# A change to a kernel

A Trainium2 kernel in raw Bass. Each change is traced through the code before it is run; then its result is given, and at the end why.

## The inputs

From the reference program:

~~~python
D_MODEL = 1024
BATCH = 1
SEQ = 1024
DEPTH = 1
GRID_W = 64
CTX_LEN = 256
MLSTM_HEADS = 4
MLSTM_DH = 128
MLSTM_W = MLSTM_HEADS * MLSTM_DH
MLSTM_CHUNK = 64
QK_CONV = 3
N_GATES = 4 * MLSTM_HEADS
ATTN_HEADS = 8
KV_HEADS = 2
ATTN_DH = 64
ATTN_W = ATTN_HEADS * ATTN_DH
KV_W = KV_HEADS * ATTN_DH
GQA_GROUP = ATTN_HEADS // KV_HEADS
WINDOW = 128
ATTN_BLOCK = 128
ROPE_BASE = 10000.0
ROPE_AXIS_PAIRS = ATTN_DH // 4
MIX_W = MLSTM_W + ATTN_W
IN_SPLITS = (2 * MLSTM_W, 3 * MLSTM_W, 4 * MLSTM_W, 4 * MLSTM_W + N_GATES,
             4 * MLSTM_W + N_GATES + ATTN_W, 4 * MLSTM_W + N_GATES + ATTN_W + KV_W)
IN_COLS = 4 * MLSTM_W + N_GATES + ATTN_W + 2 * KV_W
D_FF = 2816
FFN_CONV = 3
EPS = 1e-6
POOL_WINDOWS = (2, 4, 8, 16)
POOL_GROUP = D_MODEL // 8
POOL_WIDTH = len(POOL_WINDOWS) * POOL_GROUP
DIL_PAIRS = ((128, 1), (512, 4), (2048, 16))
DIL_HEADS_PER_GROUP = 4
DIL_HEADS = len(DIL_PAIRS) * DIL_HEADS_PER_GROUP
DIL_HEAD_DIM = 64
REL_BUCKETS = 32
def setup_inputs(seed=0):
    out = dict(first_inputs(seed))
    for name, value in second_inputs(seed + 1).items():
        if name != "x":
            out[name + "_2"] = value
    return out
def setup_inputs(seed=0):
    import zlib
    import numpy as np
    out = dict(_drawn_inputs(seed))
    spreads = {}
    factors = {'ctx': 2.746,
     'norm_mix': 8.0,
     'norm_ffn': 7.132,
     'qk_conv_b': 64.0,
     'mlstm_norm': 8.0,
     'attn_sink': 8.0,
     'ffn_conv_b': 8.0,
     'attn_norm_g_2': 4.157,
     'pool_scale_2': 6.547,
     's5_a_re_2': 64.0,
     's5_a_im_2': 28.352,
     's5_log_dt_2': 30.144,
     's5_b_re_2': 40.448,
     's5_b_im_2': 39.688,
     's5_c_re_2': 40.776,
     's5_c_im_2': 39.776,
     'ffn_norm_g_2': 13.094,
     'final_norm_g_2': 8.019,
     'rel_bias_2': 3.092}
    for name, (base, spread) in spreads.items():
        noise = np.random.default_rng([zlib.crc32(name.encode()), seed]).standard_normal(out[name].shape)
        drawn = base * np.exp(spread * noise) if base else spread * noise
        out[name] = jnp.asarray(drawn.astype(out[name].dtype))
    for name, factor in factors.items():
        out[name] = (out[name] * factor).astype(out[name].dtype)
    return out
~~~

## The kernel

This version passes the check below. Parts that the changes do not touch are left out, as marked.

~~~python
from contextlib import ExitStack
import numpy as np
import concourse.bass as bass
from concourse import mybir
F32 = mybir.dt.float32
F32R = mybir.dt.float32r
ALU = mybir.AluOpType
ACT = mybir.ActivationFunctionType
AX = mybir.AxisListType
P = 128
D = 1024
DK = D // P
T = 1024
TC = 256
TA = T + TC
NB = T // P
# ... lines 17 to 35 left out
        self.sem, self.base = sem, 0
class Chain:
    def __init__(self, sem):
        self.sem, self.eng, self.base, self.n = sem, None, 0, 0
# ... lines 40 to 61 left out
        self.ps = ctx.enter_context(nc.psum_tensor("ps", [P, 8, BANK], F32))
# ... lines 63 to 70 left out
    def sem(self, name):
        sem = self.nc.alloc_semaphore(name=name)
        if not self.lasting:
            self.stage_sems.append(sem)
        return sem
# ... lines 76 to 79 left out
    def sb(self, name, shape, ctx=None, dtype=F32):
        self.names[name] = self.names.get(name, 0) + 1
        if self.names[name] > 1:
            name = f"{name}_{self.names[name]}"
        return (ctx or self.ctx).enter_context(self.nc.sbuf_tensor(name, shape, dtype))
# ... lines 85 to 189 left out
def build(nc, io):
    with ExitStack() as ctx:
# ... lines 192 to 196 left out
        ident, ones = c.sb("ident", [P, P]), c.sb("ones", [P, P])
# ... lines 198 to 204 left out
        x_saved = nc.dram_tensor("x_saved0", (P, DK, T), F32, kind="Internal").ap()
        mix_saved = nc.dram_tensor("mix_saved", (P, DK, T), F32, kind="Internal").ap()
        with ExitStack() as s1:
# ... lines 208 to 218 left out
            with ExitStack() as s2:
                mixT = mlstm(c, io, gates, ahead, late, xT, ident, mix_saved, ada, x_saved, s2)
# ... lines 221 to 241 left out
def opening(c, io, xT, ident, ones, ada, gains, gainx, h, h_hi, h_lo, x_saved, s5):
# ... lines 243 to 246 left out
    with ExitStack() as tmp:
# ... lines 248 to 265 left out
        vec_loaded, vec_turned, vec_ready, sc_ready, cleared, picked, dt_ready = (
            c.sem("op_" + n) for n in ("vec_loaded", "vec_turned", "vec", "sc", "cleared", "picked", "dt"))
        row_loaded, saved, wa_loaded = ([c.sem(f"op_{n}{s}") for s in range(count)] for n, count in (("rows", 4), ("saved", 2), ("wa", 5)))
        rooted, inverted, raw_turned, raw_dve, raw_act, n_turned, n_dve, n_act, squared = (
            c.sem("op_" + n) for n in ("root", "inverse", "raw", "raw_dve", "raw_act", "n", "n_dve", "n_act", "squared"))
# ... lines 271 to 285 left out
        with nc.Block() as block:
# ... lines 287 to 327 left out
            def _(pe):
# ... lines 329 to 354 left out
                def turn(g):
                    pe.wait_ge(row_copied, g + 1)
                    if g == 0:
                        pe.wait_ge(picked, 1)
                        pe.wait_ge(vec_ready, 1)
                    if g == EARLY:
                        pe.wait_ge(ada_early, 1)
                    for m in range(WC // P):
                        last = nc.tensor.matmul(acc[:, (WC // P) * g + m, :], ada_rows[:, g % 2, m * P:(m + 1) * P], pick[:, :], start=True, stop=True)
                    last.then_inc(turned, 1)
                def mod(g):
                    if g:
                        turn(g - 1)
                    else:
                        pe.wait_ge(sc_ready, 1)
# ... lines 370 to 389 left out
            def _(dve):
# ... lines 391 to 394 left out
                def constants():
# ... lines 396 to 398 left out
                    nc.vector.tensor_copy(vec_rows[32:48, 2, :].rearrange("q (g s) -> q g s", g=2),
                                          dt_rows[32:48, :].unsqueeze(2).to_broadcast([16, 2, 64])).then_inc(dt_ready, 1)
# ... lines 401 to 404 left out
                def inverse(b):
                    dve.wait_ge(rooted, b + 1)
                    step(nc.vector.reciprocal(rs[:, b:b + 1], ss[:, b:b + 1]))
                    if b >= 2:
                        dve.wait_ge(n_turned, b - 1)
                    nc.vector.tensor_scalar(diag[:, b % 2, :], ident[:, :], rs[:, b:b + 1], None, ALU.mult).then_inc(inverted, 1)
# ... lines 411 to 431 left out
                for b in range(LAST):
# ... lines 433 to 439 left out
                    if b < NBA:
                        inverse(b)
# ... lines 442 to 452 left out
            def _(act):
# ... lines 454 to 463 left out
                def conditioned():
                    act.wait_ge(vec_ready, 1)
                    act.wait_ge(cleared, 1)
                    nc.scalar.activation(sc[:, :, 0:2], c.vec[:, 0, 48:64].rearrange("p (j k) -> p k j", j=2), ACT.Silu).then_inc(sc_ready, 1)
# ... lines 468 to 510 left out
                for b in range(NBA, LAST):
                    for i in range(2):
                        mod_row(2 * b + i)
                        for k in range(4 * (b - NBA) + 2 * i, 4 * (b - NBA) + 2 * i + 2):
                            if k >= 2:
                                modulate(k, 0, T, 0)
                            modulate(k, T, TC, 1)
# ... lines 518 to 543 left out
class TileStream:
    def __init__(self, c, name, jobs, hi, lo, bank, bufs, per=3):
        self.per, self.products = per, 3 * DK // per
        self.c, self.jobs, self.hi, self.lo, self.bank = c, jobs, hi, lo, bank
# ... lines 548 to 554 left out
        for i, (loads, chunks, put, turn) in enumerate(jobs):
# ... lines 556 to 624 left out
    def pe(self, pe):
        nc, ps = self.c.nc, self.c.ps
        for slot in range(self.slots):
# ... lines 628 to 641 left out
            if j == self.per - 1 and q - 1 in self.turn_no:
                self.turn(pe, q - 1)
            yield
    def turn(self, pe, q):
        i, ci, at, size = self.chunks[q]
        bank, ident, stage, place = self.jobs[i][3]
        pe.wait_ge(self.emptied[q % 2], q // 2 + 1)
        if self.turn_no[q]:
            pe.wait_ge(self.taken, self.turn_no[q])
        for b in range(size // P):
            last = self.c.nc.tensor.transpose(self.c.ps[:, bank, b * P:(b + 1) * P], stage[:, at + b * P:at + (b + 1) * P], ident[:, :])
        last.then_inc(self.turned, 1)
# ... lines 654 to 686 left out
def attention(c, io, h_hi, h_lo, scratch, ident, mix_saved, bufs, gates):
    nc = c.nc
    w_in = io["w_in"][0].rearrange("(k p) n -> p k n", p=P)
    with ExitStack() as tmp:
        flat = scratch[:, :, :].rearrange("p k t -> p (k t)")
        qT = flat[:, 0:4 * T].rearrange("p (g t) -> p g t", g=4)
        kT = flat[:, 4 * T:4 * T + 2 * TA].rearrange("p (g t) -> p g t", g=KVH)
        va = flat[:, 4 * T + 2 * TA:4 * T + 3 * TA].rearrange("p (b e) -> p b e", e=P)
        mixT = c.sb("mixT", [P, DK, T], tmp)
        W = 3 * P
        stage = c.sb("stage", [P, TA], tmp)
        rope, swap = c.sb("rope", [P, 2, T], tmp), c.sb("swap", [P, P], tmp)
        mask, sink = c.sb("band", [P, W], tmp), c.sb("sink", [P, AH], tmp)
# ... lines 700 to 713 stand in the diff
            def put(eng, ci, at, size, acc):
                if m:
                    eng.wait_ge(roped, m)
                if m == 1:
                    eng.wait_ge(st_.turned, 3)
                if m == 0 and ci == 2:
                    c.act.on(nc.scalar)(nc.scalar.mul(kT[0:64, 0, T:TA], acc[0:64], 0.125))
                    return nc.scalar.mul(kT[64:128, 1, T:TA], acc[64:128], 0.125)
                dst = stage[:, at:at + size]
                return eng.tensor_copy(dst, acc) if eng is nc.vector else eng.copy(dst, acc)
# ... lines 724 to 728 left out
        def values_take(eng, b, n, acc):
            return eng.tensor_copy(va[:, b:b + n, :], acc) if eng is nc.vector else eng.copy(va[:, b:b + n, :], acc)
        def gate_put(m):
            def put(eng, ci, at, size, acc):
                dst = mixT[:, m, at:at + size]
# ... lines 734 to 757 left out
        def side_pe(pe):
            def rotate(m):
# ... lines 760 to 764 left out
                if units_before(m):
                    pe.wait_ge(band_read, units_before(m))
# ... lines 767 to 769 left out
            def scores(u):
# ... lines 771 to 775 left out
                if u:
                    pe.wait_ge(band_read, u)
                    pe.wait_ge(ctx_read, u)
                if u >= 2:
                    pe.wait_ge(t_c0, u - 1)
                if u >= 3:
                    pe.wait_ge(y_out, u - 2)
# ... lines 783 to 786 left out
                for h, r in enumerate(part):
                    last = nc.tensor.matmul(c.ps[:, C + h, 0:TC], q[h], kT[r, g // 2, T:TA], start=True, stop=True)
                last.then_inc(sc_ready, 1)
            def tile_at(x):
                return (TR + x // 4, (x % 4) * P) if x < 8 else (C, TC + (x - 8) * P)
            def turn(u):
                lo, hi, off = band(units[u][0])
                nk = (hi - lo) // P + 2
                pe.wait_ge(exp_ready, u + 1)
                if u:
                    pe.wait_ge(t_dve, u)
                    pe.wait_ge(t_act, u)
                if u == 0:
                    st_.wait_job(pe, 1)
                    pe.wait_ge(st_.taken, 3)
                if u + 1 < N:
                    pe.wait_ge(ctx_read, u + 2)
                for x in range(2 * nk):
                    bank, at = tile_at(x)
                    last = nc.tensor.transpose(c.ps[:, bank, at:at + P], lg[:, u % 2, x // nk, (x % nk) * P:(x % nk + 1) * P], ident[:, :])
                last.then_inc(t_ready, 1)
            def outputs(u):
                n, g = units[u]
                lo, hi, off = band(n)
                nk = (hi - lo) // P + 2
                pe.wait_ge(t_dve, u + 1)
                pe.wait_ge(t_act, u + 1)
                if u + 2 < N:
# ... lines 815 to 831 stand in the diff
                elif kind == "s" and u < N:
# ... lines 833 to 843 stand in the diff
            def rotate(m):
                dve.wait_ge(swapped, m + 1)
                sw = c.ps[:, A:A + 2, :].rearrange("p b t -> p (b t)")
                for lo, hi, dst, s in ([(0, P, qT[:, m - 1, :], 1.0)] if m else
                                       [(0, 64, kT[0:64, 0, 0:T], 0.125), (64, P, kT[64:128, 1, 0:T], 0.125)]):
                    step(nc.vector.scalar_tensor_tensor(dst, sw[lo:hi, :], s, rope[lo:hi, 1, :], ALU.mult, ALU.mult))
                    step(nc.vector.scalar_tensor_tensor(stage[lo:hi, 0:T], stage[lo:hi, 0:T], s, rope[lo:hi, 0, :], ALU.mult, ALU.mult))
                    step(nc.vector.tensor_tensor(dst, dst, stage[lo:hi, 0:T], ALU.add))
                dve.nop().then_inc(roped, 1)
            def top(u):
# ... lines 854 to 858 left out
                dve.wait_ge(sc_ready, u + 1)
                if u >= 2:
                    dve.wait_ge(t_ready, u - 1)
                step(nc.vector.tensor_tensor(lg[:, s, :, 0:bw], c.ps[:, A:A + 2, 0:bw],
                                             mask[:, off:off + bw].unsqueeze(1).to_broadcast([P, 2, bw]), ALU.add))
                dve.nop().then_inc(band_read, 1)
                step(nc.vector.tensor_copy(lg[:, s, :, bw + TC], sink[:, 2 * g:2 * g + 2]))
                dve.wait_ge(ctx_read, u + 1)
                step(nc.vector.tensor_reduce(st[:, u % 4, 0, :], lg[:, s, :, 0:bw + TC + 1], AX.X, ALU.max))
                step(nc.vector.tensor_scalar(st[:, u % 4, 0, :], st[:, u % 4, 0, :], -1.0, None, ALU.mult))
                dve.nop().then_inc(max_ready, 1)
            def turned(u):
                dve.wait_ge(t_ready, u + 1)
# ... lines 872 to 886 stand in the diff
                elif kind == "s" and u < N:
                    top(u)
# ... lines 889 to 894 stand in the diff
            step = c.act.on(act)
            def context(u):
                lo, hi, off = band(units[u][0])
                bw, s = hi - lo, u % 2
                act.wait_ge(sc_ready, u + 1)
                if u >= 2:
                    act.wait_ge(t_ready, u - 1)
                nc.scalar.copy(lg[:, s, :, bw:bw + TC], c.ps[:, C:C + 2, 0:TC]).then_inc(ctx_read, 1)
            def exps(u):
                lo, hi, off = band(units[u][0])
# ... lines 905 to 911 stand in the diff
                last.then_inc(exp_ready, 1)
            def turned(u):
                nk = (band(units[u][0])[1] - band(units[u][0])[0]) // P + 2
                act.wait_ge(t_ready, u + 1)
                if u >= 2:
                    act.wait_ge(pv_ready, u - 1)
                to = pt[:, u % 2].rearrange("p h x q -> p (h x q)")
                if nk == 5:
                    nc.scalar.copy(to[:, 2 * BANK:2 * BANK + 2 * P], c.ps[:, C, TC:TC + 2 * P]).then_inc(t_c0, 1)
# ... lines 921 to 930 stand in the diff
                nc.scalar.activation(mixT[:, 2 * x:2 * x + 2, :], mixT[:, 2 * x:2 * x + 2, :], ACT.Sigmoid).then_inc(gated, 1)
            for kind, u in plan:
                if kind == "s":
                    if u < N:
                        context(u)
                    if u == 0:
                        exps(0)
                elif kind == "o":
                    if u + 2 < N:
# ... lines 940 to 946 stand in the diff
                        gate(GATED[u])
                yield
            gate(1)
        def side_sp(sp):
            for kind, u in plan:
                if kind == "rope" and u == 0:
                    sp.dma_start(swap[:, :], io["k_swap"]).then_inc(consts, 16)
                    sp.dma_start(rope[:, :, :], io["k_rope"]).then_inc(consts, 16)
                    sp.dma_start(mask[:, :], io["k_band"]).then_inc(consts, 16)
                    sp.dma_start(sink[:, :], bass.AP(io["attn_sink"].tensor, 0, [[0, P], [1, AH]])).then_inc(consts, 16)
                if kind == "rope" and u == 1:
# ... lines 958 to 961 left out
                if kind == "t" and u and u % NB == 0:
                    g = u // NB - 1
                    sp.wait_ge(y_out, NB * (g + 1))
                    sp.dma_start(mix_saved[:, 4 + g, :], mixT[:, 4 + g, :]).then_inc(mix_stored, 16)
                yield
            for x in range(2):
                sp.wait_ge(gated, x + 1)
                for m in (2 * x, 2 * x + 1):
                    sp.dma_start(mix_saved[:, m, :], mixT[:, m, :]).then_inc(mix_stored, 16)
        first = [0, 1] + order[1:order.index(1)] + order[order.index(1) + 1:]
        with nc.Block() as block:
            @block.sync
            def _(sp):
# ... lines 975 to 978 left out
                sp.wait_ge(mix_stored, 16 * 8)
# ... lines 980 to 998 left out
def mlstm(c, io, st, ahead, late, xT, ident, mix_saved, ada, x_saved, s2):
    nc = c.nc
    R = 32 + MH
# ... lines 1002 to 1012 left out
    with ExitStack() as tmp:
        PADW = TA + 3
        pad = c.sb("pad", [P, PADW], tmp)
        li, lf, C = (c.sb("gate_" + n, [R, TA], tmp) for n in ("i", "f", "c"))
        gb = c.sb("gb", [R, 2], tmp)
        zero = c.sb("zero", [R, P], tmp)
        small = c.sb("small", [R, 4, NBA], tmp)
        fall = c.sb("fall", [R, NBA], tmp)
# ... lines 1021 to 1024 left out
        def gate_put(eng, ci, at, size, acc):
            eng.wait_ge(cleared, 2)
            chain = c.dve.on(eng) if eng is nc.vector else c.act.on(eng)
            for x, (d, dst) in enumerate(((0, li), (0, lf), (1, li), (1, lf))):
                if ci == 2:
                    to = slice(0, TC)
                elif d:
                    to = slice(TA - at - size, TA - at)
                else:
                    to = slice(TC + at, TC + at + size)
# ... lines 1035 to 1063 left out
        st.jobs[0][2] = gate_put
# ... lines 1065 to 1095 left out
        spans = [(slice(T, TA), slice(0, TC)), (slice(0, T), slice(TC, TA))]
        natural = ((slice(T, TA), slice(0, TC)), (slice(0, T), slice(TC, TA)))
        def gates_dve(dve):
# ... lines 1099 to 1108 left out
            step(nc.vector.scalar_tensor_tensor(lf[:, :], lf[:, :], 0.0, C[:, :], ALU.min, ALU.subtract))
# ... lines 1110 to 1118 left out
            for b in range(NBA):
                cut = slice(b * P, (b + 1) * P)
                step(nc.vector.tensor_tensor_scan(C[:, cut], zero[:, :], li[:, cut], NEG, ALU.add, ALU.max))
# ... lines 1122 to 1125 left out
            step(nc.vector.tensor_tensor(small[:, 1, :], blk(C)[:, :, P - 1], small[:, 0, :], ALU.add))
# ... lines 1127 to 1131 left out
            before = small[:, 2, 1:NBA - 1].unsqueeze(2).to_broadcast([R, NB, P])
            step(nc.vector.tensor_tensor(blk(C)[:, 2:NBA, :], blk(C)[:, 2:NBA, :], before, ALU.max))
            yield
            step(nc.vector.tensor_tensor(lf[:, TC:TA], lf[:, TC:TA], C[:, TC:TA], ALU.add))
            yield
            for d in range(2):
                step(nc.vector.tensor_scalar(flat[64 + 32 * d:64 + 32 * d + MH, at + TA + 1:at + TA + 1 + T], rev(lf[rows_of(d), TC:TA], d), -1.0, 88.0, ALU.mult, ALU.min))
                yield
            step(nc.vector.tensor_tensor(blk(lf)[:, 2:NBA, :], before, blk(C)[:, 2:NBA, :], ALU.subtract))
            yield
            for d in range(2):
                step(nc.vector.tensor_copy(carry[rows_of(d), :], rev(lf[rows_of(d), TC:TA], d)))
                yield
                step(nc.vector.tensor_scalar(negC[rows_of(d), :], rev(C[rows_of(d), TC:TA], d), -1.0, None, ALU.mult))
# ... lines 1146 to 1153 left out
            step(nc.vector.tensor_tensor(blk(li), blk(li), small[:, 1, :].unsqueeze(2).to_broadcast([R, NBA, P]), ALU.add))
            yield
            for d in range(2):
                for nat_s, proc_s in natural:
                    step(nc.vector.tensor_copy(C[rows_of(d), nat_s], rev(li[rows_of(d), proc_s], d)))
# ... lines 1159 to 1170 left out
        def gates_act(act):
            step = c.act.on(act)
            act.wait_ge(soft_wanted, 1)
            step(nc.scalar.activation(C[:, :], lf[:, :], ACT.Abs))
            step(nc.scalar.activation(C[:, :], C[:, :], ACT.Exp, scale=-1.0))
            step(nc.scalar.activation(C[:, :], C[:, :], ACT.Ln, bias=1.0))
# ... lines 1177 to 1192 left out
        def gates_pe(pe):
# ... lines 1194 to 1203 left out
            for b in range(NBA):
                for w, src in enumerate((lf, C)):
# ... lines 1206 to 1245 left out
    mixT = mlstm_chunks(c, late, qkT, v, negC, carry, keyw, floor, decay, sel, c.vec[:, 0, 116:120], ident, mix_saved)
# ... lines 1247 to 1254 left out
    def __init__(self, load, split, bank, early, vector=None):
        self.load, self.split, self.bank, self.early, self.vector = load, split, bank, early, vector
# ... lines 1257 to 1278 left out
def product_norm(c, name, w, k_tiles, src, x, gate, first, bufs, h, gain, shift=None, outer=None, save=None, other=None, ahead=None, in_place=False, kept=None, lead=None, follow=None):
    nc = c.nc
    K, R, DEFER = k_tiles, 5, 4
# ... lines 1282 to 1356 left out
    def scalar(act):
        step = c.act.on(act)
# ... lines 1359 to 1364 left out
        def inverse(half):
            mean = c.ps[:, late[-1] if half == 0 else mean_bank, :]
            act.wait_ge(mean_ready, half + 1)
            if half == 0:
                act.wait_ge(added, 1)
            else:
                act.wait_ge(squared, 2 * DK)
            nc.scalar.activation(r1(half), mean, ACT.Ln, scale=1.0 / D, bias=c.eps[:, 0:1]).then_inc(mean_read, 1)
            act.wait_ge(mean_read, (half + 1) if outer is None else 3 * half + 1)
            if outer is not None:
                step(nc.scalar.activation(root(half), r1(half), ACT.Exp, scale=-1.0))
                act.nop().then_inc(mean_read, 1)
            nc.scalar.activation(r1(half), r1(half), ACT.Exp, scale=-0.5).then_inc(r_ready, 1)
            if outer is not None:
                act.wait_ge(mean_read, 3 * half + 3)
                step(nc.scalar.activation(r12(half), root(half), ACT.Ln, scale=1.0 / D, bias=c.eps[:, 0:1]))
                act.wait_ge(r_ready, 2 * half + 1)
                nc.scalar.activation(r12(half), r12(half), ACT.Exp, scale=-0.5).then_inc(r_ready, 1)
# ... lines 1383 to 1408 left out
    def vector(dve):
        step = c.dve.on(dve)
# ... lines 1411 to 1438 left out
        def inverse(half):
            if outer is None:
                dve.wait_ge(r_ready, half + 1)
                return
            dve.wait_ge(mean_ready, half + 1)
            dve.wait_ge(mean_read, 3 * half + 2)
            nc.vector.tensor_tensor(root(half), c.ps[:, late[0] if half == 0 else mean_bank + 1, :], root(half), ALU.mult).then_inc(mean_read, 1)
            dve.wait_ge(r_ready, 2 * half + 2)
            step(nc.vector.tensor_tensor(r12(half), r12(half), r1(half), ALU.mult))
# ... lines 1448 to 1498 left out
        step = c.pool.on(pool)
# ... lines 1500 to 1577 left out
def seven_down(c, name, w, x, gate, first, h, gain, outer, save, ahead, kept, lead):
    nc = c.nc
    KH, R, S, H, DONE = FK // 2, 5, 4, DK // 2, 2
    N = 7 * KH
# ... lines 1582 to 1587 left out
    lo = put("lo", [P, R, 2, BANK], F32R, H_AT + 4 * S * BANK + 8 * R * BANK)
# ... lines 1589 to 1601 left out
    bank = lambda q, j: c.ps[:, (ODD if q % 2 else EVEN)[j], :]
# ... lines 1603 to 1654 left out
    def scalar(act):
        step = c.act.on(act)
# ... lines 1657 to 1660 left out
        def inverse(half):
            mean = bank(half, 0)
            act.wait_ge(mean_ready, half + 1)
            nc.scalar.activation(r1(half), mean, ACT.Ln, scale=1.0 / D, bias=c.eps[:, 0:1]).then_inc(mean_read, 1)
            act.wait_ge(mean_read, (half + 1) if outer is None else 3 * half + 1)
            if outer is not None:
                step(nc.scalar.activation(root(half), r1(half), ACT.Exp, scale=-1.0))
                act.nop().then_inc(mean_read, 1)
            nc.scalar.activation(r1(half), r1(half), ACT.Exp, scale=-0.5).then_inc(r_ready, 1)
            if outer is not None:
                act.wait_ge(mean_read, 3 * half + 3)
                step(nc.scalar.activation(r12(half), root(half), ACT.Ln, scale=1.0 / D, bias=c.eps[:, 0:1]))
                act.wait_ge(r_ready, 2 * half + 1)
                nc.scalar.activation(r12(half), r12(half), ACT.Exp, scale=-0.5).then_inc(r_ready, 1)
# ... lines 1675 to 1710 left out
    def vector(dve):
        step = c.dve.on(dve)
# ... lines 1713 to 1735 left out
        def inverse(half):
            if outer is None:
                dve.wait_ge(r_ready, half + 1)
                return
            dve.wait_ge(mean_ready, half + 1)
            dve.wait_ge(mean_read, 3 * half + 2)
            nc.vector.tensor_tensor(root(half), bank(half, 1), root(half), ALU.mult).then_inc(mean_read, 1)
            dve.wait_ge(r_ready, 2 * half + 2)
            step(nc.vector.tensor_tensor(r12(half), r12(half), r1(half), ALU.mult))
# ... lines 1745 to 1844 left out
        step = c.pool.on(pool)
# ... lines 1846 to 1908 left out
def seven_products(c, io, name, w, h, plain, shift, spots, kept, taps, follow):
    nc = c.nc
    ring_at, free_at = spots
    RING, N, H = 8, 7, DK // 2
# ... lines 1913 to 1932 left out
    READ = {1: 1, 2: 4, 3: 6, 4: 2, 5: 5, 6: 7}
    order = [(0, 0), (0, 1), (1, 0), (1, 1)] + [(t, i) for t in range(FK) for i in range(2 if t < 2 else 0, N)]
    place = {step: e for e, step in enumerate(order)}
    stored, sums_stored = ([c.sem(f"{name}_{n}{s}") for s in range(2)] for n in ("stored", "sums_stored"))
# ... lines 1937 to 1958 left out
    def store(sp, t):
        sp.wait_ge(out_made, t + 1)
        if t % 2:
            sp.dma_start(kept[:, t // 2, 1:3, :], out[:, 1, :].rearrange("p (s n) -> p s n", s=2)).then_inc(stored[1], 16)
        else:
            sp.dma_start(kept[:, t // 2, 0, :], out[:, 0, LEFT]).then_inc(stored[0], 16)
# ... lines 1965 to 1968 left out
    def sums_of_pair(dve, pair):
# ... lines 1970 to 1980 left out
        dve.wait_ge(stored[0], 16 * (pair + 1))
# ... lines 1982 to 2011 left out
    def lead_load(sp, u):
# ... lines 2013 to 2020 left out
        elif u == 14:
            for sem in stored + sums_stored:
# ... lines 2023 to 2040 left out
    def multiply(dve, t):
        dve.wait_ge(act_made, t + 1)
        if t >= 2:
            dve.wait_ge((stored if t % 2 else sums_stored)[1], 16 * (t // 2))
# ... lines 2045 to 2211 left out
def mlstm_chunks(c, late, qkT, v, negC, carry, keyw, floor, decay, sel, mgain, ident, saved):
# ... lines 2213 to 2216 left out
    units = [(d, j, (NB + j, NB + 1 - j)[d] if j < 2 else (j - 2, NBA - 1 - j)[d]) for j in range(NBA) for d in range(2)]
    N = len(units)
# ... lines 2219 to 2224 left out
    with ExitStack() as tmp:
        ktok, hsum, mask, sq = carve(late[:, 0], [NBA * 512, NB * 512, 2 * P, 512])
        mixT = carve(late[:, 1], [DK * T])[0].rearrange("p (k t) -> p k t", k=DK)
# ... lines 2228 to 2234 left out
        st = c.sb("ml_st", [P, 2, 2, MH, E1], tmp)
# ... lines 2236 to 2240 left out
        (a_ready, e_ready, s_ready, w_ready, bc_ready, qs_ready, vw_ready, c_ready, st_ready, o_ready, o_taken, h_ready,
         part_ready, part_used, sq_ready, rs_ready, hn_ready, t_ready, y_ready) = (
            c.sem("ml_" + n) for n in ("arg", "exp", "score", "w", "bc", "qs", "vw", "cst", "st", "out", "out_taken", "h",
# ... lines 2244 to 2247 left out
        O, C = wide(4), wide(6)
        with nc.Block() as block:
            @block.sync
            def _(sp):
                sp.dma_start(mixT, saved).then_inc(mix_loaded, 16)
# ... lines 2253 to 2268 left out
        with nc.Block() as block:
            @block.tensor
            def _(pe):
                def prepare(u):
# ... lines 2273 to 2278 left out
                    nc.tensor.matmul(heads(0), ident[:, :], mask[:, d, :].unsqueeze(1).to_broadcast([P, MH, P]), start=True, stop=False,
                                     skip_group_check=True)
# ... lines 2281 to 2317 left out
                def turn(n):
                    b = closing[n]
                    pe.wait_ge(hn_ready, n + 1)
                    if n:
                        pe.wait_ge(y_ready, n)
                    for h in range(MH):
                        last = nc.tensor.transpose(heads(3)[:, h, :], hsum[:, b, h, :], ident[:, :])
                    last.then_inc(t_ready, 1)
# ... lines 2326 to 2390 left out
            def _(dve):
# ... lines 2392 to 2404 left out
                def state(u):
# ... lines 2406 to 2410 left out
                    if j == 0:
                        nc.vector.tensor_copy(new, C).then_inc(st_ready, 1)
# ... lines 2413 to 2439 left out
                def scale(n):
                    b = closing[n]
                    dve.wait_ge(rs_ready, n + 1)
                    nc.vector.tensor_tensor(hsum[:, b], hsum[:, b], ss[:, b, :].unsqueeze(2).to_broadcast([P, MH, P]), ALU.mult).then_inc(hn_ready, 1)
                def store(n):
# ... lines 2445 to 2447 left out
                    dve.wait_ge(t_ready, n + 1)
# ... lines 2449 to 2507 left out
def turn_out(c, io, xT, ident, down):
    nc = c.nc
    SLOTS, EARLY = 4, NB // 2
    rows = nc.alloc_sbuf_tensor_at("out_rows", [P, SLOTS, D], F32, offset=H_AT)
    turned, dve_copied, act_copied = c.sem("out_turned"), c.sem("out_dve"), c.sem("out_act")
    stored = [c.sem(f"out_stored{s}") for s in range(SLOTS)]
    bank = lambda b, half: c.ps[:, 4 + 2 * (b % 2) + half, :]
    def free(eng, b):
        if b >= SLOTS:
            eng.wait_ge(stored[b % SLOTS], 16 * (b // SLOTS))
# ... lines 2518 to 2539 left out
    def sync(sp):
        for b in range(NB):
# ... lines 2542 to 2546 left out
            sp.dma_start(io["out"][0, b * P:(b + 1) * P, :], rows[:, b % SLOTS, :]).then_inc(stored[b % SLOTS], 16)
        for s in range(SLOTS):
            sp.wait_ge(stored[s], 16 * (NB // SLOTS))
    return Programs(sync, scalar, vector, lambda pool: None, tensor)
class Stream:
    def __init__(self, c, name, jobs, hi, lo, turn_bank, ctx, at=None):
        self.c, self.jobs, self.hi, self.lo, self.turn_bank = c, jobs, hi, lo, turn_bank
# ... lines 2554 to 2561 left out
        self.units = 2 * len(jobs)
# ... lines 2563 to 2606 left out
    def pe(self, pe):
        nc, ps = self.c.nc, self.c.ps
        def turn(i, x):
            if not 0 <= i < len(self.jobs) or self.jobs[i][2] is None:
                return
            number = 2 * self.turn_no[i] + x
            for h in range(2):
                pe.wait_ge(self.emptied[h], i + 1)
            if number:
                pe.wait_ge(self.taken, number)
            for b in range(4):
                last = nc.tensor.transpose(ps[:, self.turn_bank, b * P:(b + 1) * P], self.jobs[i][2](self.stage, 4 * x + b), self.ident)
            last.then_inc(self.turned, 1)
# ... lines 2620 to 2704 left out
def pool_and_dilated(c, io, st, ahead, yT, spare, ident, s2):
# ... lines 2706 to 2785 left out
    st.stage = c.sb("stage", [P, T], s2)
# ... lines 2787 to 2789 left out
    sub_ready, e_ready, y_ready, y_turned, y_copied = (c.sem("dily_" + n) for n in ("sub", "exp", "y", "turned", "copied"))
# ... lines 2791 to 2797 left out
    def side_pe(pe):
# ... lines 2799 to 2819 left out
        for n in range(3):
            sem, cut, qk, (lg, pt) = dsem[n], cuts[n], qk_of[n], (lgpt_of[n][:, 0], lgpt_of[n][:, 1])
            vd = v_dil[:, n % 2]
            def scores(b):
# ... lines 2824 to 2831 left out
                last.then_inc(sem["scores"], 1)
            def turn(b):
                pe.wait_ge(sem["exp"], b + 1)
                if b:
                    pe.wait_ge(sem["t_dve"], b)
                    pe.wait_ge(sem["t_act"], b)
                for part in range(1 + cut[b][1]):
                    for m in range(DH):
                        last = nc.tensor.transpose(c.ps[:, TR + part, m * P:(m + 1) * P], lg[:, b % 2, part, m * P:(m + 1) * P], ident[:, :])
                last.then_inc(sem["t"], 1)
            def outputs(b):
                prev = cut[b][1]
                pe.wait_ge(sem["t_dve"], b + 1)
                pe.wait_ge(sem["t_act"], b + 1)
# ... lines 2846 to 2852 left out
                last.then_inc(sem["pv"], 1)
# ... lines 2854 to 2871 left out
        for s in range(N_MIX):
            b = s - 2
            if 0 <= b < NB:
# ... lines 2875 to 2877 left out
                if b == NB - 1:
                    last.then_inc(y_turned, 1)
            yield
    def side_dve(dve):
        step = c.dve.on(dve)
# ... lines 2883 to 2908 left out
        for n in range(3):
            sem, cut, (lg, pt) = dsem[n], cuts[n], (lgpt_of[n][:, 0], lgpt_of[n][:, 1])
            bs = bias[:, n % 2]
            def largest(b):
                s, parts = b % 2, 1 + cut[b][1]
                dve.wait_ge(sem["scores"], b + 1)
# ... lines 2915 to 2927 left out
            def turned(b):
                dve.wait_ge(sem["t"], b + 1)
                if b >= 2:
                    dve.wait_ge(sem["pv"], b - 1)
                step(nc.vector.tensor_copy(pt[:, b % 2, 0, :], c.ps[:, TR, :]))
                dve.nop().then_inc(sem["t_dve"], 1)
                step(nc.vector.reciprocal(stat[:, b, 2, :], stat[:, b, 1, :]))
            def output(b):
                dve.wait_ge(sem["pv"], b + 1)
                if b == 0 and n:
                    dve.wait_ge(o_stored, (64, 80)[n - 1])
                step(nc.vector.tensor_tensor(o[:, b, 0:DH * DE].rearrange("p (h r e) -> p r h e", r=2, e=DE),
                                             c.ps[:, OB, 0:DH * DE].rearrange("p (h r e) -> p r h e", r=2, e=DE),
                                             stat[:, b, 2, :].rearrange("p (r h) -> p r h", r=2).unsqueeze(3).to_broadcast([P, 2, 2, DE]), ALU.mult))
                dve.nop().then_inc(sem["o"], 1)
# ... lines 2943 to 2988 left out
    def side_act(act):
        step = c.act.on(act)
# ... lines 2991 to 2996 left out
        for s in range(N_POOL):
            for n, h in pieces[2 * s:2 * s + 2]:
                act.dma_start(skewed[ORDER[n], h:h + 1], off[h:h + 1, ORDER[n], :].unsqueeze(1).to_broadcast([1, P, SKEW])).then_inc(skew_stored[n], 16)
# ... lines 3000 to 3005 left out
        for n in range(3):
            sem, cut, (lg, pt) = dsem[n], cuts[n], (lgpt_of[n][:, 0], lgpt_of[n][:, 1])
            def exps(b):
# ... lines 3009 to 3013 left out
                act.nop().then_inc(sem["exp"], 1)
            def turned(b):
                act.wait_ge(sem["t"], b + 1)
                if b >= 2:
                    act.wait_ge(sem["pv"], b - 1)
                if cut[b][1]:
                    step(nc.scalar.copy(pt[:, b % 2, 1, :], c.ps[:, TR + 1, :]))
                act.nop().then_inc(sem["t_act"], 1)
# ... lines 3022 to 3041 left out
        act.wait_ge(y_turned, 1)
# ... lines 3043 to 3045 left out
    def side_sp(sp):
# ... lines 3047 to 3055 left out
        for sem in ahead[2]:
# ... lines 3057 to 3070 left out
        for n in range(3):
            for s in range(N_DIL):
                if n == 2 and s == N_DIL - 1:
                    sp.wait_ge(dsem[2]["pv"], NB)
# ... lines 3075 to 3107 left out
def stick_branch(c, io, w_in, xn_hi, xn_lo, yT, spare, ident, ones, u_dram, s2):
# ... lines 3109 to 3132 left out
    st = Stream(c, "py", jobs, xn_hi, xn_lo, None, s2)
# ... lines 3134 to 3139 left out
    units = []
# ... lines 3141 to 3145 left out
    N = len(units)
    ended, e = [], 0
    for h, half, kb, q0, n, total in units:
        e += n == total - 1
        ended.append(e)
    z_ready, l_ready, sp_ready, hi_ready, lo_ready, sum_ready, arg_ready, r_ready, w_ready, pv_ready, y_ready, made, d_ready = (
        c.sem("sb_" + n + "_done") for n in ("z", "l", "sp", "hi", "lo", "sum", "arg", "r", "w", "pv", "y", "made", "d"))
# ... lines 3153 to 3155 left out
    if True:
        def side_pe(pe):
            def logits(u):
                h, half, kb, q0, n, _ = units[u]
# ... lines 3160 to 3166 left out
                if own(u):
                    last = nc.tensor.matmul(c.ps[:, 2 + u % 2, q0:q0 + P], ident[:, :], tri[:, 1, :], start=False, stop=True,
                                            skip_group_check=True)
                last.then_inc(z_ready, 1)
            def sums(u):
                q0, n = units[u][3], units[u][4]
                R = c.ps[:, 4 + u % 2, :]
# ... lines 3174 to 3180 left out
                nc.tensor.matmul(R[:, q0:BANK], later[:, :], s_lo[:, u % 4, q0:BANK], start=False, stop=True,
                                 skip_group_check=True).then_inc(sum_ready, 1)
            def rest_of_block(u):
                q0, n, total = units[u][3:6]
                R = c.ps[:, 4 + u % 2, :]
# ... lines 3186 to 3191 left out
                nc.tensor.matmul(R[:, q0:BANK], upto[:, :], s_lo[:, u % 4, q0:BANK], start=False, stop=True,
                                 skip_group_check=True).then_inc(r_ready, 1)
            def values(u):
                h, half, kb, q0, n, total = units[u]
# ... lines 3196 to 3198 left out
                nc.tensor.matmul(c.ps[:, 6 + u % 2, q0:BANK], v[:, kb, h * SB_E:(h + 1) * SB_E], d[:, u % 4, q0:BANK],
                                 start=(n == 0), stop=(n == total - 1), skip_group_check=True).then_inc(pv_ready, 1)
# ... lines 3201 to 3214 left out
        def side_act(act):
# ... lines 3216 to 3226 left out
            def weights(u):
# ... lines 3228 to 3230 left out
            def emit(u):
                h, half, kb, q0, n, total = units[u]
                if n == total - 1:
                    act.wait_ge(pv_ready, u + 1)
# ... lines 3235 to 3262 left out
        def side_dve(dve):
# ... lines 3264 to 3268 left out
            def soft(u):
# ... lines 3270 to 3273 left out
                if u >= 4:
                    dve.wait_ge(pv_ready, u - 3)
# ... lines 3276 to 3327 left out
class S5Tables:
    def __init__(self, c, io, ident, s5, wide, ctx):
        self.c, self.io, self.ident, self.s5 = c, io, ident, s5
# ... lines 3331 to 3348 left out
        self.loaded, self.ramp_loaded, self.stored = (c.sem("s5_" + n) for n in ("loaded", "ramp_loaded", "stored"))
# ... lines 3350 to 3364 left out
    def act(self, act):
        nc, step = self.c.nc, self.c.act.on(act)
# ... lines 3367 to 3378 left out
        step(nc.scalar.activation(lbr, ab, ACT.Sin, scale=-1.0, bias=self.half_pi[:, 0:1]))
# ... lines 3380 to 3387 left out
        act.dma_start(self.s5["cp"], self.cp[:, :, :, :, :]).then_inc(self.stored, 16)
# ... lines 3389 to 3398 left out
        act.dma_start(self.s5["bm"], self.bm).then_inc(self.stored, 16)
# ... lines 3400 to 3404 left out
        act.dma_start(self.s5["cs"], cs).then_inc(self.stored, 16)
        yield
        act.wait_ge(self.k_taken, 9)
        act.dma_start(self.s5["kern"], self.kern).then_inc(self.stored, 16)
        act.wait_ge(self.stored, 64)
        yield
    def pool(self, pool):
        nc, step = self.c.nc, self.c.pool.on(pool)
# ... lines 3413 to 3427 left out
        c, nc, step = self.c, self.c.nc, self.c.dve.on(dve)
# ... lines 3429 to 3588 left out
def merge(c, io, s5, xn_hi, xn_lo, yT, spare, s2):
# ... lines 3590 to 3614 left out
    gated, y_summed, y_taken, added, waited = (c.sem("mg_" + n) for n in ("gated", "y_sum", "y_taken", "added", "waited"))
# ... lines 3616 to 3618 left out
    in_loaded, out_loaded, y_stored = ([c.sem(f"s5_{n}{m}") for m in range(4)] for n in ("in", "mats", "stored"))
# ... lines 3620 to 3634 left out
    def scalar(act):
        for j, (i, k, g, first, _) in enumerate(steps):
# ... lines 3637 to 3647 left out
            if not g and first:
# ... lines 3649 to 3651 left out
                for m in range(M):
                    nc.scalar.activation(sig[:, m, :], c.ps[:, m, :], ACT.Sigmoid).then_inc(gated, 1)
# ... lines 3654 to 3664 left out
    def vector(dve):
        def take(i):
            for m in range(M):
                dve.wait_ge(y_summed, i * M + m + 1)
                dve.wait_ge(gated, i * M + m + 1)
# ... lines 3670 to 3723 left out
        step = c.pool.on(pool)
# ... lines 3725 to 3798 left out
    def tensor(pe):
# ... lines 3800 to 3820 left out
        def gate_rows():
            pe.wait_ge(y_back, 16 * 4)
            for t in range(4):
                pe.wait_ge(glu_loaded[t % 2], 32 * (t // 2 + 1))
                if t == 0:
                    pe.wait_ge(gated, GLU_AT * M)
# ... lines 3827 to 3836 left out
        for j, (i, k, g, first, last_k) in enumerate(steps):
# ... lines 3838 to 3847 left out
            if first and g:
                if i:
                    pe.wait_ge(gated, i * M)
# ... lines 3851 to 3885 left out
    def lead_bank(pe, m):
        if m < M:
            pe.wait_ge(gated, len(segs) * M)
# ... lines 3889 to 3976 left out
~~~

## The check

Each version is built for the chip and then run in the instruction-level simulator with its race detector on. The run must end, and the outputs must be finite and agree with the reference within bounds. A version can fail by a data race, a semaphore race, a deadlock, NaN or inf, wrong values, a read of memory that it has not written, or a refusal by the build. The simulator fills memory that was never written with NaN and refuses most reads of bytes that still belong to an earlier tile.

## Change 1, to the kernel above

~~~diff
--- before.py
+++ after.py
@@ -700,14 +700,14 @@
         lg = c.sb("lg", [P, 2, 2, W + TC + 1], tmp)
         st = c.sb("st", [P, 4, 3, 2], tmp)
         pt = c.sb("pt", [P, 2, 2, 5, P], tmp)
-        y = c.sb("y", [P, 2, P], tmp)
+        rb = c.sb("rb", [P, 2, P], tmp)
         A, C, TR = 2, 4, 6
         units = [(n, g) for g in range(AH // 2) for n in range(NB)]
         N = len(units)
         consts, dup, swapped, roped = (c.sem("at_" + n) for n in ("consts", "dup", "swapped", "roped"))
-        sc_ready, band_read, ctx_read, max_ready, exp_ready, t_ready, t_dve, t_c0, t_act, pv_ready, y_scaled, y_turned, y_out, gated, mix_stored = (
-            c.sem("at_" + n) for n in ("scores", "band_read", "ctx_read", "max", "exp", "t", "t_dve", "t_c0", "t_act", "pv", "y_scaled",
-                                       "y_turned", "y_out", "gated", "stored"))
+        sc_ready, band_read, ctx_read, max_ready, exp_ready, t_ready, t_dve, t_c0, t_act, pv_ready, rb_ready, rb_turned, rb_back, y_out, gated, mix_stored = (
+            c.sem("at_" + n) for n in ("scores", "band_read", "ctx_read", "max", "exp", "t", "t_dve", "t_c0", "t_act", "pv", "rb", "rb_turned", "rb_back",
+                                       "y_out", "gated", "stored"))
         def cols(at):
             return [(0, w_in[:, :, at:at + P])]
         def to_stage(m):
@@ -815,17 +815,15 @@
                     pe.wait_ge(ctx_read, u + 3)
                 if u:
                     pe.wait_ge(y_out, u)
-                for h in range(2):
-                    for x in range(nk):
-                        kb = lo // P + x if x < nk - 2 else NB + x - (nk - 2)
-                        last = nc.tensor.matmul(c.ps[:, C + 1, TC + 64 * h:TC + 64 * h + 64],
-                                                pt[:, u % 2].rearrange("p h x q -> p (h x) q")[:, h * nk + x, :],
-                                                va[:, kb, (g // 2) * 64:(g // 2) * 64 + 64],
-                                                start=(x == 0), stop=(x == nk - 1), skip_group_check=True)
+                pe.wait_ge(rb_ready, u + 1)
+                nc.tensor.transpose(c.ps[:, C + 1, TC + P:TC + 2 * P], rb[:, u % 2, :], ident[:, :]).then_inc(rb_turned, 1)
+                weights = pt[:, u % 2].rearrange("p h x q -> p (h x) q")
+                for x in range(nk):
+                    kb = lo // P + x if x < nk - 2 else NB + x - (nk - 2)
+                    for h in range(2):
+                        last = nc.tensor.matmul(c.ps[64 * h:64 * h + 64, C + 1, TC:TC + P], va[:, kb, (g // 2) * 64:(g // 2) * 64 + 64],
+                                                weights[:, h * nk + x, :], start=(x == 0), stop=(x == nk - 1), skip_group_check=True)
                 last.then_inc(pv_ready, 1)
-            def turn_output(u):
-                pe.wait_ge(y_scaled, u + 1)
-                nc.tensor.transpose(c.ps[:, C + 1, TC + P:TC + 2 * P], y[:, u % 2, :], ident[:, :]).then_inc(y_turned, 1)
             for kind, u in plan:
                 if kind == "rope":
                     rotate(u)
@@ -833,11 +831,8 @@
                     scores(u)
                 elif kind == "o" and u >= 0:
                     outputs(u)
-                elif kind == "t":
-                    if u:
-                        turn_output(u - 1)
-                    if u < N:
-                        turn(u)
+                elif kind == "t" and u < N:
+                    turn(u)
                 yield
         def side_dve(dve):
             step = c.dve.on(dve)
@@ -872,15 +867,17 @@
                 if u >= 2:
                     dve.wait_ge(pv_ready, u - 1)
                 nc.vector.tensor_copy(pt[:, u % 2].rearrange("p h x q -> p (h x q)")[:, 0:BANK], c.ps[:, TR, :]).then_inc(t_dve, 1)
+            def inverse(u):
+                dve.wait_ge(exp_ready, u + 1)
+                if u >= 2:
+                    dve.wait_ge(y_out, u - 1)
+                nc.vector.reciprocal(rb[:, u % 2, :].rearrange("p (h e) -> p h e", h=2),
+                                     st[:, u % 4, 1, :].unsqueeze(2).to_broadcast([P, 2, 64])).then_inc(rb_ready, 1)
             def scale(u):
-                dve.wait_ge(exp_ready, u + 1)
-                step(nc.vector.reciprocal(st[:, u % 4, 2, :], st[:, u % 4, 1, :]))
+                n, g = units[u]
                 dve.wait_ge(pv_ready, u + 1)
-                if u >= 2:
-                    dve.wait_ge(y_turned, u - 1)
-                nc.vector.tensor_tensor(y[:, u % 2, :].rearrange("p (h e) -> p h e", h=2),
-                                        c.ps[:, C + 1, TC:TC + P].rearrange("p (h e) -> p h e", h=2),
-                                        st[:, u % 4, 2, :].unsqueeze(2).to_broadcast([P, 2, 64]), ALU.mult).then_inc(y_scaled, 1)
+                dve.wait_ge(rb_back, u + 1)
+                nc.vector.tensor_tensor(mixT[:, 4 + g, n * P:(n + 1) * P], c.ps[:, C + 1, TC:TC + P], rb[:, u % 2, :], ALU.mult).then_inc(y_out, 1)
             for kind, u in plan:
                 if kind == "rope":
                     rotate(u)
@@ -889,6 +886,7 @@
                 elif kind == "o" and u >= 0:
                     scale(u)
                 elif kind == "t" and u < N:
+                    inverse(u)
                     turned(u)
                 yield
         def side_act(act):
@@ -905,7 +903,7 @@
                 bw, s = hi - lo, u % 2
                 act.wait_ge(max_ready, u + 1)
                 if u >= 4:
-                    act.wait_ge(y_scaled, u - 3)
+                    act.wait_ge(rb_ready, u - 3)
                 for h in range(2):
                     last = nc.scalar.activation(lg[:, s, h, 0:bw + TC + 1], lg[:, s, h, 0:bw + TC + 1], ACT.Exp,
                                                 bias=st[:, u % 4, 0, h:h + 1], accum_out=st[:, u % 4, 1, h:h + 1])
@@ -921,10 +919,9 @@
                 else:
                     act.nop().then_inc(t_c0, 1)
                 nc.scalar.copy(to[:, BANK:2 * BANK], c.ps[:, TR + 1, :]).then_inc(t_act, 1)
-            def output(u):
-                n, g = units[u]
-                act.wait_ge(y_turned, u + 1)
-                nc.scalar.copy(mixT[:, 4 + g, n * P:(n + 1) * P], c.ps[:, C + 1, TC + P:TC + 2 * P]).then_inc(y_out, 1)
+            def bring(u):
+                act.wait_ge(rb_turned, u + 1)
+                nc.scalar.copy(rb[:, u % 2, :], c.ps[:, C + 1, TC + P:TC + 2 * P]).then_inc(rb_back, 1)
             def gate(x):
                 for m in (2 * x, 2 * x + 1):
                     st_.wait_job(act, 6 + m)
@@ -940,7 +937,7 @@
                         exps(u + 2)
                 elif kind == "t":
                     if u:
-                        output(u - 1)
+                        bring(u - 1)
                     if u < N:
                         turned(u)
                     if u in GATED:
~~~

### Trace

1. The diff, hunk by hunk.
 - Allocation: `y` becomes `rb`, both `[P, 2, P]` F32. `y_scaled` and `y_turned` go; `rb_ready`, `rb_turned`, `rb_back` come. `A, C, TR = 2, 4, 6` is unchanged.
 - PE `outputs`: waits for `rb_ready`, transposes `rb[:, u % 2, :]` into bank C+1 = 5, columns 384..511, then runs the value matmuls into bank 5, columns 256..383, with the head on partitions 64h..64h+63. `turn_output` is removed.
 - PE plan: "t" runs only `turn(u)` for u < N.
 - DVE: new `inverse(u)`, called before `turned(u)`; `scale(u)` writes `mixT` and increments `y_out`.
 - ACT `exps`: the guard on `st` reuse becomes `rb_ready >= u-3`.
 - ACT: `output` becomes `bring`, which copies bank 5 columns 384..511 to `rb` and increments `rb_back`.
 - ACT plan: at "t", `bring(u - 1)`.

2. Space and names. `rb` has exactly the shape of `y`, so there is no growth. Printed uses of `y`, `y_scaled` and `y_turned` are all replaced. There is one semaphore more (16 names against 15 in that tuple). Nothing here points at a refusal.

3. Layout. `inverse(u)` writes `rb[q, slot, 64h+e] = 1/st[q, u%4, 1, h]`. Its transpose puts 1/sum(q, h) at partition 64h+e, column q. The new product has the stationary `va[:, kb, 64 columns]` with K=128, M=64, and the moving `weights[:, h*nk+x, :]`, N=128. It gives partition 64h+e, column q. `scale` multiplies matching layouts into `mixT[:, 4+g, n*P:(n+1)*P]`, the same orientation the old transpose delivered. With nk = 5, h=1 reads tiles 5..9, and with nk = 4 tiles 4..7, as before. The values agree.

4. Legality. The output starts at partition 0 or 64 with 64 columns of the array, which matches a column tile. `scale` has one tensor input from PSUM and one from SBUF. `bring` reads PSUM on ACT and writes SBUF. `reciprocal` takes a broadcast SBUF view. No operand rule is broken by these.

5. Do the two heads' interleaved groups destroy each other's accumulation? For x=0 both use `start=True` in bank 5, h=0 on quadrants 0 and 1, h=1 on quadrants 2 and 3. The Trainium skill's PSUM page says that `first_mm` clears bits over the bank times only the quadrants written, and that groups in different quadrants are independent. The preceding transpose is complete in itself, and clearing bits leaves its data alone. This closes on the partition slice `64 * h:64 * h + 64`.

6. Reuse of `rb`. u=0: `inverse(0)` waits for `exp_ready >= 1`, writes slot 0, rb_ready=1. PE transposes it, rb_turned=1. ACT waits for 1, overwrites slot 0, rb_back=1. DVE `scale(0)` waits for pv_ready >= 1 and rb_back >= 1, y_out=1. u=2 (slot 0 again): `inverse(2)` waits for `y_out >= 1`, so `scale(0)` has read it, and through `rb_back` so have PE and ACT finished. u=17 (slot 1): it waits for y_out >= 16, made by `scale(15)`. u=31: y_out >= 30 from `scale(29)`. These counts close.

7. Reuse of `st`. `exps(4)` waits for `rb_ready >= 1`, from `inverse(0)`, the last reader of `st[:, 0, 1, :]`. `exps(31)` waits for 28, from `inverse(27)`. No reader of `st[..., 2, :]` remains in `scale`. Closed.

8. Is there a cycle? The plan's construction is left out; `u >= 0` for "o" and `bring(u - 1)` at "t" suggest the order s(u+1), o(u-1), t(u). DVE stands in `scale(u-1)` until ACT reaches `bring(u-1)` one plan entry later. ACT's `exps(u+1)` in between needs `max_ready >= u+2`, from `top(u+1)`, already issued by DVE. PE's transpose needs `inverse(u-1)` from t(u-1), earlier. Within the attention work there is no cycle. Whether stream work between the entries needs DVE cannot be read, since those lines are left out; no finding is taken from it. The last trip: `bring(31)` comes at t(32), and the old `output(31)` relied on the same entry.

9. Who touches bank 5 while whom? Take u=0 in `outputs`:
 - `nc.tensor.transpose(c.ps[:, C + 1, TC + P:TC + 2 * P], rb...).then_inc(rb_turned, 1)`
 - then at once `nc.tensor.matmul(c.ps[64 * h:64 * h + 64, C + 1, TC:TC + P], ...)`, 2·nk of them, with `pv_ready` on the last.
 ACT's `bring(0)` has a single wait, `act.wait_ge(rb_turned, 1)`, then `nc.scalar.copy(rb[...], c.ps[:, C + 1, TC + P:TC + 2 * P])`. Does anything hold the matmuls until `rb_back`, or the copy until `pv_ready`? The PE waits in `outputs` are t_dve, t_act, ctx_read, y_out >= u and rb_ready, all ahead of the transpose. `bring` never waits for `pv_ready`. Both `rb_back` and `pv_ready` meet only later, in `scale`. So the ACT read of bank 5, all four quadrants, is unordered with the PE writes to bank 5, which also cover all four quadrants.

10. Do disjoint columns excuse it? The bytes are 384..511 against 256..383. The PSUM page says that a TensorE write and a ScalarE read in the same bank and quadrant collide even at disjoint columns, that the chip raises an error and reads return wrong data, and that semaphores must guard by bank and quadrant. The kernel follows that rule elsewhere: `outputs` waits for `ctx_read >= u+3`, though `context` reads bank 5 only in columns 0..255 and `outputs` writes from 256 on. In the old code ACT's `output(u-1)` read bank 5 after `turn_output`, PE's next work was `turn(u)` in banks 6, 7 and C = 4, and the next writes to bank 5 waited for `y_out`, made by that very copy. That guard now counts `scale` and protects only the following unit.

11. Could another ACT wait order the copy in effect? Before `bring(u-1)` ACT may be busy with `exps(u+1)`, waiting for `max_ready`. That depends on the scores, not on the value matmuls of u-1, so it could only delay the copy by chance. A middle trip, u=16, has the same picture: rb_turned=17 frees the copy while 8 or 10 matmuls of unit 16 are ahead. The last trip, u=31, has no following `exps`, so ACT is likelier still to read during the matmuls. The suspicion stands for every unit.

12. Remaining places. The DVE read of bank 5 in `scale(u)` waits for both `pv_ready` and `rb_back`, and the next `outputs` waits for `y_out >= u + 1`. `scores(u)` with u >= 3 waits for y_out >= u-2, i.e. `scale(u-3)`. `scale(u-2)` is separated from `scores(u)` on bank 5 by DVE order only: for u=3, `scale(1)` stands at o(1), after s(3) in the inferred order. `scores(3)` precedes `outputs(1)` on PE, so `scale(1)` follows by `pv_ready`. `side_sp` stores after y_out = 8, 16, 24, 32, now made by DVE's actual write. Closed.

13. Weighing. Values, counts and buffer reuse hold; a stall through the unseen stream lines is possible but unsupported. The forecast is a PSUM bank conflict in bank 5 between ACT's `bring` copy and PE's value matmuls, with nothing ordering them, first possible at unit 0. What remains for a pass is that the copy never overlaps in time and the check judges only by overlap.

Verdict before the run: it fails with a data race (chance of passing: 12 in 100).

### Result

The version failed with a data race.

~~~text
PsumBankConflict: PSUM bank conflict (core 0): Activation READ(ps) and the earlier PE WRITE(ps) both use PSUM bank 5, partitions 0-31, and nothing orders them: the earlier instruction is PE instruction #745 and engine Activation is only synchronized with PE instructions through #738.
Prior Instruction I-1977 :  PE Matmult out=[dt.float32@ps_set+2816:[[4096, 64], [1, 128]]] in=[dt.float32@pt_set+384:[[2560, 128], [1, 128]], dt.float32@xT_set+7808:[[8192, 128], [1, 64]]] start_tensor_calc=False stop_tensor_calc=True tile_size=(128, 64) tile_position=(0, 0) 
Current Instruction I-4315 : ACT TensorCopy wait:S[at_rb_turned]>=1 out=[dt.float32@rb_set:[[256, 128], [1, 128]]] in=[dt.float32@ps_set+2944:[[4096, 128], [1, 128]]]  update:S[at_rb_back]++1
~~~

## Trying a fix

Step 9 found it: PE #745, a value matmul at partitions 0-63, is unordered with `bring`'s bank 5 read; `rb_turned>=1` covers PE only through #738. `bring` needs `pv_ready`. Its call moves to the "o" entry, so that `scale` waits across no entry boundary for ACT.

~~~diff
--- before.py
+++ after.py
@@ -922,4 +922,5 @@
             def bring(u):
                 act.wait_ge(rb_turned, u + 1)
+                act.wait_ge(pv_ready, u + 1)
                 nc.scalar.copy(rb[:, u % 2, :], c.ps[:, C + 1, TC + P:TC + 2 * P]).then_inc(rb_back, 1)
             def gate(x):
@@ -936,7 +937,7 @@
                     if u + 2 < N:
                         exps(u + 2)
+                    if u >= 0:
+                        bring(u)
                 elif kind == "t":
-                    if u:
-                        bring(u - 1)
                     if u < N:
                         turned(u)
~~~

The copy now follows every value matmul of its unit. `scale` waits for `rb_back`, and the next bank 5 writes, likely `scores(u + 3)` and then `outputs(u + 1)`, wait for `y_out >= u + 1`, so they follow both reads. ACT at "o" needs only PE work of that entry or earlier ones, as DVE does. The unseen stream interleaving could still close a cycle, and the first conflict may have hidden another fault; both seem less likely than a pass. Chance of passing: 77 in 100.

The patched version passed the check.

The run confirms that waiting for `pv_ready` cures the fault in the simulator; the patched version was not run on a chip. The copy no longer overlaps its unit's matmuls, and ACT now waits for them at "o". The `rb_turned` wait has become redundant. The message did not ask for the moved call: it guards against a stall that no run showed, rests partly on the left-out plan, and was not tested alone. At "o" the engines need more than the PE work that the try names: ACT's `exps(u + 2)` also waits for DVE's `max_ready`, and DVE's `scale(u)` also waits for ACT's `rb_back`.

## Why change 1 failed

The deciding rule, in the message and on the Trainium skill's PSUM page, is that two engines must be ordered per bank and quadrant, not per address.

Before the change, ACT's copy waited for `y_turned`, and PE's next writes to bank 5 waited for that copy's `y_out`.

A chip could be harmed where the two accesses overlap in time: that page reports a collision error even for disjoint columns, and mostly wrong data for the colliding reader.

The trace in hindsight. The forecast was right, and by the real cause. Steps 9 and 10 decided it.

Step 12 has one false phrase: "by DVE order only". DVE order does not hold PE; `scores(3)` precedes `outputs(1)` in PE order, and `scale(1)` waits for `pv_ready >= 2`, as the same step then says.

Step 8 inferred the plan order from printed conditions, since the lines that build the plan are left out. The stall it left open, with `bring(u - 1)` at "t", is not tested by the patched version, which calls `bring(u)` at "o". The pass does support the layout, counts and buffer reuse of steps 3 to 7.

To carry over. When a PSUM result and a matmul group share a bank, and another engine is released by an increment placed between them, check that its read is ordered with every later matmul into that bank and quadrant, even at disjoint columns.
